# A change to a kernel

A Trainium2 kernel in raw Bass. Each change is traced through the code before it is run; then its result is given, and at the end why.

## The inputs

From the reference program:

~~~python
D_MODEL = 1024
BATCH = 1
SEQ = 1024
DEPTH = 2
GRID_W = 64
HEAD_DIM = 64
N_BRANCH = 4
BRANCH_W = 256
Q_BLOCK = 128
ROPE_THETA = 10000.0
EPS = 1e-6
NEG_INF = -1e30
MLA_HEADS = 4
MLA_Q_LORA = 256
MLA_KV_LORA = 128
MLA_NOPE = 64
MLA_ROPE = 32
MLA_V = 64
GQA_HEADS = 4
GQA_KV_HEADS = 2
DIL_PATTERNS = ((128, 1), (512, 4), (2048, 16))
DIL_GROUPS = 3
DIL_HEADS = 4
WIN_HEADS = 4
WIN_KV_HEADS = 2
WIN_HALF = 128
WIN_BLOCK = 128
T5_BUCKETS = 32
T5_MAX_DIST = 1024
T5_HEADS = DIL_GROUPS * DIL_HEADS + WIN_HEADS
IN_WIDTHS = (
    MLA_Q_LORA, MLA_KV_LORA, MLA_ROPE,
    GQA_HEADS * HEAD_DIM, GQA_KV_HEADS * HEAD_DIM, GQA_KV_HEADS * HEAD_DIM,
    DIL_GROUPS * DIL_HEADS * HEAD_DIM, DIL_GROUPS * DIL_HEADS * HEAD_DIM, DIL_GROUPS * DIL_HEADS * HEAD_DIM,
    WIN_HEADS * HEAD_DIM, WIN_KV_HEADS * HEAD_DIM, WIN_KV_HEADS * HEAD_DIM,
    N_BRANCH * BRANCH_W,
    N_BRANCH * D_MODEL,
)
IN_WIDTH = sum(IN_WIDTHS)
_drawn_inputs = setup_inputs
def setup_inputs(seed: int = 0) -> dict:
    key = jax.random.key(seed)
    ks = jax.random.split(key, 16)
    f32 = jnp.float32
    def nrm(k, shape, scale):
        return jax.random.normal(k, shape, f32) * scale
    def gain(k, shape):
        return 1.0 + 0.05 * jax.random.normal(k, shape, f32)
    return {
        "x": nrm(ks[0], (BATCH, SEQ, D_MODEL), 1.0),
        "norm_g": gain(ks[1], (DEPTH, D_MODEL)),
        "w_in": nrm(ks[2], (DEPTH, D_MODEL, IN_WIDTH), D_MODEL ** -0.5),
        "mla_q_norm_g": gain(ks[3], (DEPTH, MLA_Q_LORA)),
        "mla_kv_norm_g": gain(ks[4], (DEPTH, MLA_KV_LORA)),
        "w_mla_q_up": nrm(ks[5], (DEPTH, MLA_Q_LORA, MLA_HEADS * (MLA_NOPE + MLA_ROPE)), MLA_Q_LORA ** -0.5),
        "w_mla_kv_up": nrm(ks[6], (DEPTH, MLA_KV_LORA, MLA_HEADS * (MLA_NOPE + MLA_V)), MLA_KV_LORA ** -0.5),
        "gqa_q_norm_g": gain(ks[7], (DEPTH, HEAD_DIM)),
        "gqa_k_norm_g": gain(ks[8], (DEPTH, HEAD_DIM)),
        "win_sink": nrm(ks[9], (DEPTH, WIN_HEADS), 0.5),
        "t5_table": nrm(ks[10], (T5_BUCKETS, T5_HEADS), 0.2),
        "w_branch": nrm(ks[11], (DEPTH, N_BRANCH, BRANCH_W, D_MODEL), BRANCH_W ** -0.5),
        "w_out": nrm(ks[12], (DEPTH, D_MODEL, D_MODEL), D_MODEL ** -0.5),
        "final_norm_g": gain(ks[13], (D_MODEL,)),
    }
def setup_inputs(seed=0):
    import zlib
    import numpy as np
    out = dict(_drawn_inputs(seed))
    spreads = {}
    factors = {'norm_g': 6.371,
     'mla_q_norm_g': 8.0,
     'mla_kv_norm_g': 8.0,
     'gqa_q_norm_g': 8.0,
     'gqa_k_norm_g': 8.0,
     'win_sink': 8.0,
     't5_table': 4.069}
    for name, (base, spread) in spreads.items():
        noise = np.random.default_rng([zlib.crc32(name.encode()), seed]).standard_normal(out[name].shape)
        drawn = base * np.exp(spread * noise) if base else spread * noise
        out[name] = jnp.asarray(drawn.astype(out[name].dtype))
    for name, factor in factors.items():
        out[name] = (out[name] * factor).astype(out[name].dtype)
    return out
~~~

## The kernel

This version passes the check below. Parts that the changes do not touch are left out, as marked.

~~~python
from contextlib import ExitStack
import numpy as np
import concourse.bass as bass
from concourse import mybir
F32 = mybir.dt.float32
F32R = mybir.dt.float32r
ALU = mybir.AluOpType
ACT = mybir.ActivationFunctionType
AX = mybir.AxisListType
P = 128
S = 1024
D = 1024
DEPTH = 2
ST = S // P
KC = D // P
HALF = 512
NB = 4
BW = 256
BC = BW // P
HD = 64
HEADS = 4
# ... lines 22 to 54 left out
def shape_constants():
# ... lines 56 to 58 left out
    for kind, ((half, dilation), stride) in enumerate(zip(PATTERNS + ((WIN, 1),), STRIDES + (1,))):
        onehot[t5_bucket(off * stride), kind, np.arange(TOEP)] = 1.0
        seen = (off * stride % dilation == 0) & (np.abs(off * stride) <= half * dilation)
# ... lines 62 to 82 left out
    def inc(self, ins, sem, n=1):
        ins.then_inc(sem, n)
        self.total[sem] = self.total.get(sem, 0) + n
# ... lines 86 to 93 left out
def build(nc, x, norm_g, w_in, q_norm_g, kv_norm_g, w_q_up, w_kv_up, gqa_q_g, gqa_k_g, win_sink,
          t5_table, w_branch, w_out, final_g, c_onehot, c_mask, c_rope_a, c_rope_b, c_ident,
          out):
    with ExitStack() as ctx:
# ... lines 98 to 160 left out
        yn = rows_buf[:, 0:2 * BW].rearrange("p (b c) -> p b c", b=2)
# ... lines 162 to 211 left out
        ps = ctx.enter_context(nc.psum_tensor("ps", [P, 8, HALF], F32))
# ... lines 213 to 229 left out
        w_hi = sem("w_hi")
        w_split = sem("w_split")
# ... lines 232 to 259 left out
        stack_twice = sem("stack_twice")
        stack_rest = sem("stack_rest")
# ... lines 262 to 269 left out
        o_freed_dve = sem("o_freed_dve")
# ... lines 271 to 296 left out
        mid_sems = raw_in + x_in + [w_hi, w_split, tok_used, xh_set, xl_set]
# ... lines 298 to 305 left out
        tiles = []
# ... lines 307 to 319 left out
        units = []
        o_counts = {"dve": 0, "act": 0}
        def unit(q, k, bias, chunks, who, **more):
# ... lines 323 to 326 left out
            bank = ps[:, s % 2 * w:(s % 2 + 1) * w, :].rearrange("p b n -> p (b n)")
# ... lines 328 to 340 left out
        branches = []
        for n in range(NB):
# ... lines 343 to 358 left out
                b["passes"].append(dict(tiles=t, units=(u0, len(units))))
# ... lines 360 to 368 left out
                b["passes"].append(dict(tiles=t, units=(u0, len(units))))
            elif n == 2:
                for g, r in enumerate(STRIDES):
                    L = S // r
                    table_g = bias_mid if g == 1 else biasb
                    for hp in range(2):
# ... lines 375 to 382 left out
                        place = {w[:2]: i for i, w in enumerate(windows)}
# ... lines 384 to 403 left out
                        b["passes"].append(dict(tiles=t, units=(u0, len(units)), g=g, hp=hp, windows=windows))
# ... lines 405 to 419 left out
                b["passes"].append(dict(tiles=t, units=(u0, len(units)), windows=[(0, P * j, P) for j in range(ST)]))
# ... lines 421 to 448 left out
        def plan_units(u0, u1, y_by_tile, passes=()):
# ... lines 450 to 463 left out
        def dense_steps(b):
# ... lines 465 to 470 left out
            def tiles_of(s):
                count, more = divmod(s + 1 - u0, HEADS * at_once)
                return range((count - 1) * at_once, count * at_once) if begun(s) and more == 0 else range(0)
# ... lines 474 to 508 left out
        fill_bank, fill_freed_at = [], []
        tile_used_at = {}
        merges = toks = silus = copies = rests = 0
        fill_kind, fill_copy = [], []
        for b in branches:
# ... lines 514 to 516 left out
            for p in steps:
                tt = b["gate_tiles"] if p is b else p["tiles"]
                p["gate_fill" if p is b else "fill"] = len(fill_bank)
                for j, t in enumerate(tt):
                    for _ in range(2):
# ... lines 522 to 526 left out
                        kind = "gate" if p is b else ("kqv"[j] if n == 2 else "kqqv"[j])
# ... lines 528 to 553 left out
        def stack_at(p, kind, j, e):
            if "g" in p:
                if kind == "q":
                    return cq_stack[p["hp"]][:, e, :], cq_stack[p["hp"]][:, e, :]
                return ck_stack[p["hp"]][e][:, 0, :], ck_stack[p["hp"]][e][:, 1, :]
            if kind == "q":
                return bq_stack[:, 2 * e + j - 1, :], bq_stack[:, 2 * e + j - 1, :]
            return bk_stack[:, e, 0, :], bk_stack[:, e, 1, :]
        def fill_tokens(p, half):
            if "g" not in p:
                return lambda a: a[:, half * HALF:(half + 1) * HALF], lambda bank: bank
            r = STRIDES[p["g"]]
            w = HALF // r
            return (lambda a: a.rearrange("p (c l) -> p l c", c=r)[:, half * w:(half + 1) * w, :],
                    lambda bank: bank.rearrange("p (l c) -> p l c", c=r))
# ... lines 569 to 578 left out
        def _(sp):
# ... lines 580 to 589 left out
            with sp.Fori(0, DEPTH) as l:
# ... lines 591 to 601 left out
                def load_tile(t):
                    source, parts, branch, kk = tiles[t]
                    if t >= 2:
                        sp.wait_ge(w_split, t - 1)
# ... lines 606 to 618 left out
                for t in branches[0]["tok_tiles"][:2]:
# ... lines 620 to 630 left out
                for t in branches[0]["tok_tiles"][2:]:
# ... lines 632 to 640 left out
                for b in branches[:2]:
                    for t in b["gate_tiles"] + (branches[1]["tok_tiles"] if b["n"] == 0 else []) + b["merge_tiles"]:
                        load_tile(t)
                dilated, windowed = branches[2:]
# ... lines 645 to 650 left out
                for i, p in enumerate(dil_passes):
# ... lines 652 to 654 left out
                    for t in p["tiles"]:
                        load_tile(t)
                windowed_tiles = windowed["passes"][0]["tiles"] + windowed["gate_tiles"]
# ... lines 658 to 684 left out
        def _(pe):
            pe.wait_ge(consts_in, 16 * 3)
            pe.wait_ge(table_negated, 1)
            for kind in range(4):
                pe.matmul(ps[0:HEADS, kind, :], table[:, kind * HEADS:(kind + 1) * HEADS], onehot[:, kind, :],
                          start=True, stop=True).then_inc(toep_made, 1)
            pe.wait_ge(fold_set, 1)
            with pe.Fori(0, DEPTH) as l:
# ... lines 693 to 701 left out
                def by_channel(dst, t, half, ks=range(KC), act=None):
                    toks = slice(half * HALF, (half + 1) * HALF)
# ... lines 704 to 712 left out
                def wait_fill(f):
                    if fill_bank[f] in fill_bank[:f]:
                        before = f - 1 - fill_bank[:f][::-1].index(fill_bank[f])
                        pe.wait_ge(*fill_freed_at[before])
                def fill(f, t, half):
                    wait_fill(f)
                    inc(by_channel(ps[:, fill_bank[f], :], t, half), fill_ready)
                def one_product(dst, t, half, m, ks=range(KC), act=None):
                    i, form = divmod(m, 3)
                    k = ks[i]
                    toks = slice(half * HALF, (half + 1) * HALF)
# ... lines 724 to 727 left out
                def fills_part(f0, tt, m0, m1):
                    for m in range(m0, min(m1, 2 * len(tt) * FILL_MMS)):
                        j, i = divmod(m, FILL_MMS)
                        t, f = tt[j // 2], f0 + j
                        if i == 0:
                            pe.wait_ge(w_split, t + 1)
# ... lines 734 to 737 left out
                def value_transposes(p, v):
                    g, idx, rows = p["v_groups"][v]
                    if v == 0:
                        pe.wait_ge(*fill_freed_at[p["fill"] + (5 if "g" in p else 7)])
                    wait_tbank(pe, g)
                    for i, wi in enumerate(idx):
                        ins = pe.transpose(ps[0:rows, 4 + g % 2, i * P:(i + 1) * P],
                                           window_tokens(p["windows"][wi], STRIDES[p["g"]] if "g" in p else 1),
                                           ident[:, :])
                    inc(ins, t_ready)
                def wait_operands(p):
# ... lines 749 to 754 stand in the diff
                    mms = 3 * WSLOT
                    for m in range(m0, m1):
                        h, i = divmod(m, mms)
                        t = branches[2]["merge_tiles"][h // 2]
                        count = 4 * KC + h
                        if i == 0:
                            pe.wait_ge(w_split, t + 1)
                            if h:
                                pe.wait_ge(sig_set, count)
                        if i == FILL_MMS and h:
                            pe.wait_ge(mg_done, count)
# ... lines 766 to 771 left out
                def tok_step(t, kk, st, bank, w):
                    toks = slice(st * P, (st + 1) * P)
                    dst = ps[:, bank, 0:w]
# ... lines 775 to 782 left out
                def tok_product(tt, w, enter, ready, banks=range(ST), ahead=0, kks_ahead=2):
                    for kk, t in enumerate(tt):
                        pe.wait_ge(w_split, t + 1)
# ... lines 786 to 792 left out
                tok_a = branches[0]["tok_tiles"]
                for st in range(ST):
                    if st >= ST - AHEAD:
                        ahead = st - (ST - AHEAD)
                        pe.wait_ge(xl_set, ahead + 1)
                        for kk in range(2):
                            pe.wait_ge(w_split, tok_a[kk] + 1)
# ... lines 800 to 808 left out
                def logits(s):
                    u = units[s]
                    for c in range(0, u["k"].shape[1], HALF):
                        w = min(HALF, u["k"].shape[1] - c)
                        rest = u.get("k_rest")
                        dst = u["product_at"][:, c:c + w]
                        ins = pe.matmul(dst, u["q"], u["k"][:, c:c + w], start=True, stop=rest is None)
                        if rest is not None:
                            ins = pe.matmul(dst, u["q"], rest[:, c:c + w], start=False, stop=True)
                    inc(ins, lg_ready)
                def transposes(s):
                    pe.wait_ge(exp_done, s + 1)
                    for g, chunks in units[s]["groups"]:
                        wait_tbank(pe, g)
                        for i, (m, c0, _) in enumerate(chunks):
# ... lines 824 to 826 left out
                def values(s, u0):
                    nonlocal pg
                    u = units[s]
                    if s - 2 >= u0:
                        v = units[s - 2]
                        pe.wait_ge(o_freed_dve if v["who"] == "dve" else o_freed_act, v["o_count"])
                    n, total = 0, len(u["chunks"])
                    for g, chunks in u["groups"]:
                        who, count = tgroups[g]
                        pe.wait_ge(t_freed_dve if who == "dve" else t_freed_act, count)
                        for i, (m, _, v) in enumerate(chunks):
# ... lines 838 to 842 left out
                def merge_gate_ahead(b, i):
                    t = b["merge_tiles"][i // 2]
                    pe.wait_ge(w_split, t + 1)
                    inc(by_channel(ps[:, i, :], t, i % 2), gates_ahead)
                def transposes_part(s, part):
                    pe.wait_ge(exp_done, s + 1)
                    g, chunks = units[s]["groups"][part]
                    wait_tbank(pe, g)
                    for i, (m, c0, _) in enumerate(chunks):
                        ins = pe.transpose(ps[0:m, 4 + g % 2, i * P:(i + 1) * P],
                                           units[s]["prob"][:, c0:c0 + m], ident[:, :])
                    inc(ins, t_ready)
                def dense_attention(b):
# ... lines 856 to 861 stand in the diff
                            logits(s)
                        if paired(s - 4):
                            pair = (s - 4) // 2
                            pe.wait_ge(pair_emptied, pair + 1)
# ... lines 866 to 874 stand in the diff
                            u = units[s - 3]
                            if begun(s - 7):
                                pe.wait_ge(o_freed_dve, units[s - 7]["o_count"])
                            pe.wait_ge(t_freed_dve, tgroups[u["groups"][-1][0]][1])
                            for j, (_, _, v) in enumerate(u["chunks"]):
                                for rest in range(2):
                                    ins = pe.matmul(u["product"], v, pair_probs((s - 3) // 2, rest, j),
                                                    start=j == 0 and rest == 0, stop=j == ST - 1 and rest == 1)
                            inc(ins, pair_ready)
                        if begun(s - 1):
                            transposes_part(s - 1, 0)
                        if 0 <= s - u1 < 4:
                            i = s - u1
                            pe.wait_ge(exp_done, u1)
                            if b["n"] == 0:
                                pe.wait_ge(w_split, branches[1]["tok_tiles"][0] + 1)
                                tok_step(branches[1]["tok_tiles"][0], 0, i, i, HALF)
                            else:
                                merge_gate_ahead(b, i)
                    for v in units[u1 - 2:u1]:
                        pe.wait_ge(o_freed_dve, v["o_count"])
                def y_transposes(g, y):
                    wait_tbank(pe, g)
                    for c in range(BC):
                        ins = pe.transpose(ps[:, 4 + g % 2, c * P:(c + 1) * P], y[:, c * P:(c + 1) * P], ident[:, :])
                    inc(ins, t_ready)
# ... lines 901 to 906 left out
                for b in branches:
# ... lines 908 to 913 left out
                    for i, t in enumerate(b["gate_tiles"] if n == 1 else []):
                        pe.wait_ge(w_split, t + 1)
                        for half in range(2):
                            pe.wait_ge(mg_done, merged - 3 + 2 * i + half)
                            fill(f + 2 * i + half, t, half)
                    if n == 3:
                        for j, t in enumerate(p["tiles"][:3]):
                            pe.wait_ge(w_split, t + 1)
                            for half in range(2):
                                fill(p["fill"] + 2 * j + half, t, half)
                        for st in range(ST):
                            pe.wait_ge(yn_set, st // 4 + 1)
                            y_transposes(branches[2]["y"][st], yc[:, st // 4, st % 4, :])
                    f = p["fill"]
                    for j, t in enumerate(p["tiles"]):
                        if n == 3 and j < 3:
                            continue
                        pe.wait_ge(w_split, t + 1)
                        for half in range(2):
                            if n == 2 and j < 2:
                                pe.wait_ge(mg_done, merged - 3 + 2 * j + half)
                            fill(f + 2 * j + half, t, half)
                    if n == 3:
                        for i, t in enumerate(b["gate_tiles"]):
                            pe.wait_ge(w_split, t + 1)
                            for half in range(2):
                                fill(b["gate_fill"] + 2 * i + half, t, half)
# ... lines 941 to 979 left out
                    if n < 2:
# ... lines 981 to 984 left out
                        pe.wait_ge(*fill_freed_at[p["fill_end"] - 1])
# ... lines 986 to 994 left out
                    if n >= 2:
                        for s in range(u0, u1 + ly):
# ... lines 997 to 1009 left out
                            if n == 2 and s < u1:
                                if i < len(b["passes"][k]["v_groups"]):
                                    value_transposes(b["passes"][k], i)
                                if k + 1 < len(b["passes"]):
                                    after = b["passes"][k + 1]
                                    fills_part(after["fill"], after["tiles"], PART * i, PART * (i + 1))
# ... lines 1016 to 1022 left out
                            if n != 2 and u0 <= s - ly < u1 and units[s - ly]["head"] == HEADS - 1:
                                v = units[s - ly]
                                pe.wait_ge(o_freed_dve, v["o_count"])
                                y_transposes(next(y), yn[:, v["st"] % 2, :])
                        for v in units[u1 - 2:u1]:
                            pe.wait_ge(o_freed_dve if v["who"] == "dve" else o_freed_act, v["o_count"])
# ... lines 1029 to 1038 left out
                    if n == 0:
                        tok_product(branches[1]["tok_tiles"], 512, lambda kk, st: None, tok_ready, ahead=4, kks_ahead=1)
                        pe.wait_ge(tok_freed, 2 * ST)
                        pe.wait_ge(v_rest, 2 * ST)
                    for i, t in enumerate(b["merge_tiles"]):
                        pe.wait_ge(w_split, t + 1)
                        for half in range(2):
# ... lines 1046 to 1057 left out
                            if n == 0 and i >= 4:
                                st = 2 * (i - 4) + half
                                pe.wait_ge(rope_set, ST + st + 1)
                                for g, heads in zip(branches[1]["prep"][st], (range(4), range(4, 6))):
                                    wait_tbank(pe, g)
                                    for j, h in enumerate(heads):
                                        twice = b_out[:, h, :, :].rearrange("p x c -> p (x c)")
                                        ins = pe.transpose(ps[:, 4 + g % 2, j * P:(j + 1) * P], twice, ident[:, :])
# ... lines 1066 to 1081 left out
        def _(act):
# ... lines 1083 to 1089 left out
            with act.Fori(0, DEPTH) as l:
                inc = counts.inc
                chain = Chain(act, act_chain, counts)
                def empty_group(g, dst, src, scale=1.0):
                    act.wait_ge(t_ready, g + 1)
                    inc(act.activation(dst, src, ACT.Copy, scale=scale), t_freed_act)
                for s in range(ST + 2):
                    if s < ST:
                        if s >= 2:
                            act.wait_ge(xt_ready, s - 1)
                        inc(act.activation(prob[:, s % 2, :], acc_x[:, s, :], ACT.Copy, scale=rstd[:, s:s + 1]), xn_set)
                    if 0 <= s - 2:
                        st = s - 2
                        act.wait_ge(xg_set, st + 1)
                        inc(act.activation(xh[:, :, st * P:(st + 1) * P], xg[:, st % 2, :, :], ACT.Copy), xh_set)
                pg = 0
                def exps(s, u0):
# ... lines 1107 to 1120 left out
                    if u.get("sink"):
                        i = s - branches[3]["passes"][0]["units"][0]
# ... lines 1123 to 1125 left out
                def dilated_out(s):
# ... lines 1127 to 1129 left out
                    inc(act.activation(cst[:, i, u["e"], 0:HD], u["o"], ACT.Copy), o_freed_act)
                    if u["e"] == 0:
                        return
                    act.wait_ge(o_freed_act, u["o_count"])
# ... lines 1134 to 1140 left out
                for st in range(ST):
                    act.wait_ge(tok_ready, st + 1)
                    inc(act.activation(araw[:, st, :], ps[:, A_BANKS[st], 0:A_W], ACT.Copy), tok_freed)
                def empty_fill(p, j, n):
                    f = p["fill"] + j
                    j, half = divmod(j, 2)
                    kind = fill_kind[f]
                    act.wait_ge(fill_ready, f + 1)
                    bank = ps[:, fill_bank[f], :]
                    if kind == "v":
                        inc(act.activation(vT[:, half * HALF:(half + 1) * HALF], bank, ACT.Copy), fill_freed)
                        return
                    place, seen = fill_tokens(p, half)
                    for e in range(2):
                        own = slice(e * HD, (e + 1) * HD)
# ... lines 1156 to 1167 stand in the diff
                    empty_group(g, dst[0:rows, idx[0]:idx[0] + len(idx), :],
                                ps[0:rows, 4 + g % 2, 0:len(idx) * P].rearrange("p (t c) -> p t c", c=P))
                def merge_gate(count, bank, dst, ring):
                    act.wait_ge(mg_ready, count + 1)
                    if count % 16 >= ring:
                        act.wait_ge(mg_done, count + 1 - ring)
                    inc(act.activation(dst, ps[:, bank, :], ACT.Sigmoid), sig_set)
                def silu_sigmoid(b, j):
                    f = b["gate_fill"] + j
# ... lines 1177 to 1182 left out
                def merged_high(k):
                    act.wait_ge(mg_done, 6 * KC + 2 * k + 2)
                    inc(act.activation(xh[:, k, :], acc_m[:, k, :], ACT.Copy), xh_set)
                def split_high(n):
                    act.wait_ge(t_freed_dve, tgroups[branches[n]["y"][-1]][1])
                    for half in range(2):
                        toks = slice(half * HALF, (half + 1) * HALF)
                        inc(act.activation(yh[:, :, toks], gs[:, :, toks], ACT.Copy), yh_set)
                merged = 0
                for b in branches:
# ... lines 1193 to 1199 left out
                    if n == 2:
                        for j in range(2 * len(p["tiles"])):
# ... lines 1202 to 1215 left out
                    if n == 0:
                        for s in range(1, ST + 4):
# ... lines 1218 to 1220 left out
                            if s - 1 < ST:
# ... lines 1222 to 1226 left out
                                act.activation(a_qn[:, i % 2, 0:HEADS, :],
                                               ps[:, 6, 0:HEADS * QA].rearrange("p (h c) -> p h c", h=HEADS),
                                               ACT.Copy)
                                act.activation(a_qn[:, i % 2, HEADS, NOPE:QA], araw[:, i, 3 * P:3 * P + ROPE],
                                               ACT.Copy)
                                act.activation(a_kn[:, i % 2, :, 0:NOPE], heads[:, :, 0:NOPE], ACT.Copy)
                                inc(act.activation(va[:, i, :, 0:HD], heads[:, :, NOPE:], ACT.Copy), up_freed)
# ... lines 1234 to 1244 left out
                    if n < 2:
                        def high_part(x, part):
                            g = units[x]["groups"][part][0]
                            act.wait_ge(t_ready, g + 1)
                            inc(act.activation(pt_slots[:, x % SLOTS, 0, 4 * part:4 * part + 4, :],
                                               ps[:, 4 + g % 2, :].rearrange("p (j t) -> p j t", t=P), ACT.Copy), pt_high)
                        for s, begun, paired, _ in dense_steps(b):
# ... lines 1252 to 1255 left out
                            if paired(s - 3):
# ... lines 1257 to 1260 left out
                                inc(act.activation(pair_out[:, pair % 2, :], units[s - 3]["product"], ACT.Copy),
# ... lines 1262 to 1264 left out
                    if n >= 2:
                        for s in range(u0, u1 + lv):
# ... lines 1267 to 1288 left out
                            if after:
                                for j in range(2 * len(after["tiles"])):
                                    if i == emptied_in(j):
                                        empty_fill(after, j, n)
                    if n == 2:
                        for half in range(2):
                            act.wait_ge(dil_diff, half + 1)
                            inc(act.activation(d_exp, d_arg, ACT.Exp), dil_exp)
                            if half == 0:
                                for j in range(2):
                                    empty_fill(branches[3]["passes"][0], j, 3)
# ... lines 1300 to 1303 left out
                    if n == 0:
                        for st in range(ST):
                            act.wait_ge(tok_ready, ST + st + 1)
                            act.activation(b_rows[st], ps[:, st, 0:BW + P], ACT.Copy)
                            inc(act.activation(vb[st][:, :, 0:HD], ps[:, st, BW + P:].rearrange("p (h c) -> p h c", h=2),
                                               ACT.Copy), tok_freed)
                    act.wait_ge(yl_set, 2 * (n + 1))
                    for i in range(2 * KC):
# ... lines 1312 to 1316 left out
                        if n == 0 and i >= KC:
                            st = i - KC
                            for g, high in zip(branches[1]["prep"][st], (bq_stack, bk_stack[:, :, 0, :])):
                                act.wait_ge(t_ready, g + 1)
                                c = high.shape[1]
                                inc(act.activation(high[:, :, st * P:(st + 1) * P],
                                                   ps[:, 4 + g % 2, 0:c * P].rearrange("p (c t) -> p c t", c=c),
                                                   ACT.Copy), stack_high)
# ... lines 1325 to 1337 left out
            for st in range(ST):
                if st >= 2:
                    act.wait_ge(fin_done, st - 1)
                act.activation(fin_x[:, st % 2, :], acc_x[:, st, :], ACT.Copy, scale=rstd[:, st:st + 1]).then_inc(fin_scaled, 1)
        @block.vector
        def _(dve):
# ... lines 1344 to 1352 left out
            with dve.Fori(0, DEPTH) as l:
# ... lines 1354 to 1361 left out
                for s in range(ST + 1):
# ... lines 1363 to 1372 left out
                    if 0 <= s - 1:
                        st = s - 1
                        toks = slice(st * P, (st + 1) * P)
                        dve.wait_ge(xh_set, st + 1)
                        dve.wait_ge(xg_set, st + 1)
                        inc(dve.tensor_tensor(xl[:, :, toks], xg[:, st % 2, :, :], xh[:, :, toks].bitcast(F32),
                                              ALU.subtract), xl_set)
                pg = 0
                powers = 0
                def rsqrt_mean(n):
                    nonlocal powers
# ... lines 1384 to 1409 left out
                def outputs(s):
                    u = units[s]
                    dve.wait_ge(exp_done, s + 1)
                    if u.get("sink"):
                        i = s - branches[3]["passes"][0]["units"][0]
# ... lines 1415 to 1418 left out
                    inc(dve.tensor_scalar(yn[:, u["st"] % 2, h * HD:(h + 1) * HD], u["o"],
                                          rs[:, s % U_MAX:s % U_MAX + 1], None, ALU.mult), o_freed_dve)
                def gated(g, st):
                    toks = slice(st * P, (st + 1) * P)
                    dve.wait_ge(t_ready, g + 1)
                    inc(dve.tensor_tensor(gs[:, :, toks],
                                          ps[:, 4 + g % 2, 0:BC * P].rearrange("p (c t) -> p c t", c=BC),
                                          gs[:, :, toks], ALU.mult), t_freed_dve)
# ... lines 1427 to 1437 left out
                rsqrt_mean(2 * ST)
                def silu(b, j):
                    c, half = divmod(j, 2)
                    toks = slice(half * HALF, (half + 1) * HALF)
                    dve.wait_ge(silu_set, b["n"] * 2 * BC + j + 1)
                    inc(dve.tensor_tensor(gs[:, c, toks], ps[:, fill_bank[b["gate_fill"] + j], :], gs[:, c, toks],
                                          ALU.mult), silu_done)
                def stack_rests(p, f):
                    j, half = divmod(f - p["fill"], 2)
# ... lines 1447 to 1458 stand in the diff
                        dve.wait_ge(stack_high, base + e + 1)
                        if kind == "q":
# ... lines 1461 to 1469 stand in the diff
                    inc(dve.tensor_tensor(xl[:, k, :], acc_m[:, k, :], xh[:, k, :].bitcast(F32), ALU.subtract), xl_set)
                def merge_product(count, i, bank, sg):
                    c, half = divmod(i, 2)
                    dst = acc_m[:, c, half * HALF:(half + 1) * HALF]
                    dve.wait_ge(sig_set, count + 1)
                    if count < 2 * KC:
                        inc(dve.tensor_tensor(dst, ps[:, bank, :], sg, ALU.mult), mg_done)
                    else:
                        step(dve.tensor_tensor(sg, ps[:, bank, :], sg, ALU.mult))
                        inc(dve.tensor_tensor(dst, dst, sg, ALU.add), mg_done)
                merged = 0
                for b in branches:
# ... lines 1482 to 1485 left out
                    if n == 0:
# ... lines 1487 to 1492 left out
                        for s in range(ST + 4):
# ... lines 1494 to 1529 left out
                            if 0 <= s - 1 < ST:
# ... lines 1531 to 1533 left out
                                inc(dve.tensor_tensor(va[:, i, :, HD:], values, va[:, i, :, 0:HD].bitcast(F32),
                                                      ALU.subtract), v_rest)
                    u0, u1 = b["span"]
                    if n == 3:
                        dve.wait_ge(bias_in[3], 16 * HEADS)
                    y = iter(b["y"])
                    lt, lv, ly = lags(u0)
                    def rest_part(x, part):
                        g = units[x]["groups"][part][0]
                        dve.wait_ge(pt_high, 2 * x + part + 1)
                        slot, some = x % SLOTS, slice(4 * part, 4 * part + 4)
                        inc(dve.tensor_tensor(pt_slots[:, slot, 1, some, :],
# ... lines 1546 to 1558 stand in the diff
                            rest_part(s - 1, 0)
                    if n == 2:
                        for f in range(b["passes"][0]["fill"], b["passes"][0]["fill_end"]):
                            stack_rests(b["passes"][0], f)
                    if n >= 2:
                        for s in range(u0, u1 + ly):
                            if n == 2 and s < u1 and (s - u0) % 32 == 0:
                                dve.wait_ge(bias_in[(s - u0) // 32], 16 * HEADS)
                            if s < u1:
# ... lines 1568 to 1586 left out
                            if n != 2 and u0 <= s - ly < u1 and units[s - ly]["head"] == HEADS - 1:
                                gated(next(y), units[s - ly]["st"])
# ... lines 1589 to 1592 left out
                            if n == 2 and k + 1 < len(b["passes"]):
                                after = b["passes"][k + 1]
                                for j in range(2 * len(after["tiles"])):
                                    if i == emptied_in(j):
                                        stack_rests(after, after["fill"] + j)
# ... lines 1598 to 1601 left out
                    if n == 2:
                        windowed = branches[3]["passes"][0]
                        for half in range(2):
# ... lines 1605 to 1611 left out
                            for g in range(GROUPS):
                                ins = dve.tensor_tensor(d_arg4[:, g], d_min, field(g, HD), ALU.subtract)
# ... lines 1614 to 1632 left out
                            if half == 0:
                                for f in range(windowed["fill"], windowed["fill"] + 2):
                                    stack_rests(windowed, f)
                        for st in range(ST):
                            gated(b["y"][st], st)
                        for f in range(windowed["fill"] + 2, windowed["fill"] + 6):
                            stack_rests(windowed, f)
                    for half in range(2):
                        toks = slice(half * HALF, (half + 1) * HALF)
                        dve.wait_ge(yh_set, 2 * n + half + 1)
                        inc(dve.tensor_tensor(yl[:, :, toks], gs[:, :, toks], yh[:, :, toks].bitcast(F32),
                                              ALU.subtract), yl_set)
# ... lines 1645 to 1647 left out
                    if n == 0:
                        for st in range(ST):
                            dve.wait_ge(tok_freed, ST + st + 1)
                            inc(dve.tensor_tensor(vb[st][:, :, HD:], ps[:, st, BW + P:].rearrange("p (h c) -> p h c", h=2),
                                                  vb[st][:, :, 0:HD].bitcast(F32), ALU.subtract), v_rest)
                    for i in range(2 * KC):
# ... lines 1654 to 1664 left out
                        if n == 0 and c >= 4:
                            for st in (2 * (c - 4) + half,):
# ... lines 1667 to 1670 left out
                                rows = heads(b_rows[st])
                                step(dve.tensor_tensor(
                                    rows, rows, rstd[:, 6 * st:6 * st + 6].unsqueeze(2).to_broadcast([P, 6, HD]), ALU.mult))
                                for a, lo, hi in ((0, 0, 4), (1, 4, 6)):
                                    chain.add(dve.tensor_tensor(
                                        rows[:, lo:hi, :], rows[:, lo:hi, :],
                                        gqg[:, a, :].unsqueeze(1).to_broadcast([P, hi - lo, HD]), ALU.mult))
                                chain.settle()
                                chain.add(dve.tensor_tensor(
                                    heads(b_cos), rows, rope_b[:, st, 0, :].unsqueeze(1).to_broadcast([P, 6, HD]), ALU.mult))
                                for x1 in range(2):
                                    for a in range(2):
                                        at = a * 32 + x1 * 16
                                        of = a * 32 + (1 - x1) * 16
                                        chain.add(dve.tensor_tensor(
                                            heads(b_sin)[:, :, at:at + 16], rows[:, :, of:of + 16],
                                            rope_b[:, st, 1, at:at + 16].unsqueeze(1).to_broadcast([P, 6, 16]), ALU.mult))
                                chain.settle()
                                if st >= 1:
                                    dve.wait_ge(t_ready, branches[1]["prep"][st - 1][1] + 1)
# ... lines 1691 to 1698 left out
                        if n == 0 and c >= 4:
                            st = i - KC
                            gq, gk = branches[1]["prep"][st]
                            toks = slice(st * P, (st + 1) * P)
                            dve.wait_ge(stack_high, 2 * st + 1)
                            rest = bq_stack[HD:, :, toks]
                            inc(dve.tensor_tensor(rest, ps[HD:, 4 + gq % 2, :].rearrange("p (c t) -> p c t", c=HEADS),
                                                  rest.bitcast(F32), ALU.subtract), t_freed_dve)
                            dve.wait_ge(stack_high, 2 * st + 2)
                            inc(dve.tensor_tensor(bk_stack[:, :, 1, toks],
                                                  ps[:, 4 + gk % 2, 0:2 * P].rearrange("p (c t) -> p c t", c=2),
                                                  bk_stack[:, :, 0, toks].bitcast(F32), ALU.subtract), t_freed_dve)
# ... lines 1711 to 1731 left out
        def _(pool):
# ... lines 1733 to 1735 left out
            with pool.Fori(0, DEPTH) as l:
                inc = counts.inc
                highs = 0
                ahead_tiles = branches[1]["merge_tiles"][:2] + branches[3]["merge_tiles"][:1]
                def split(t):
                    nonlocal highs
                    source, parts, branch, kk = tiles[t]
# ... lines 1743 to 1746 left out
                    elif t - 2 in ahead_tiles:
                        pool.wait_ge(gates_ahead, 2 * ahead_tiles.index(t - 2) + 2)
                        parts = [tuple(a[:, t % 2, k, 0:w] for a in (wraw, wh, wl))
                                 for k in (slice(0, KC), slice(KC, WSLOT))]
                    else:
                        parts = [tuple(a[:, t % 2, 0:WSLOT if branch is not None else KC, 0:w] for a in (wraw, wh, wl))]
                    for i, (raw, high, rest) in enumerate(parts):
                        if t == out_tiles[1]:
                            pool.wait_ge(gates_done, 1)
                        elif t >= 2 and i == len(parts) - 1:
                            pool.wait_ge(*tile_used_at[t - 2])
                        highs += 1
                        inc(pool.tensor_copy(high, raw), w_hi)
                        pool.wait_ge(w_hi, highs)
                        ins = pool.tensor_tensor(rest, raw, high.bitcast(F32), ALU.subtract)
                    inc(ins, w_split)
# ... lines 1763 to 1770 stand in the diff
                        power(1, 0, 6 * ST)
                def clear(sems):
                    for s in sems:
                        if s in counts.total:
                            pool.wait_ge(s, counts.total[s])
                    for s in sems:
                        pool.sem_clear(s)
                pool.wait_ge(xh_set, ST + KC)
# ... lines 1779 to 1793 left out
def kernel(**inputs):
# ... lines 1795 to 1799 left out
    for name, a in given + list(shape_constants().items()):
        arrays[f"in_{name}_dram"] = a
        args.append(nc.dram_tensor(f"in_{name}_dram", a.shape, mybir.dt.from_np(a.dtype), kind="ExternalInput").ap())
    args.append(nc.dram_tensor("out_0_dram", (1, S, D), F32, kind="ExternalOutput").ap())
# ... lines 1804 to 1806 left out
~~~

## The check

Each version is built for the chip and then run in the instruction-level simulator with its race detector on. The run must end, and the outputs must be finite and agree with the reference within bounds. A version can fail by a data race, a semaphore race, a deadlock, NaN or inf, wrong values, a read of memory that it has not written, or a refusal by the build. The simulator fills memory that was never written with NaN and refuses most reads of bytes that still belong to an earlier tile. The race detector takes semaphore waits and drains, with what follows from them, as order. Queue order serves between TensorE's matmuls and transposes, except in the row-tile case below; on another engine it does not order a compute instruction's write after an earlier compute instruction's read, whatever the distance. It also counts as data races, when nothing orders them, two engines on one PSUM bank and 32-partition quadrant, reads included; two matmuls from different row tiles of one tiling mode into one bank and quadrant; and two Pool instructions in which different Q7 cores both read or both write the same 16 partitions, the cores being counted from each operand's start partition. A wait on an engine's compute instruction covers its earlier compute instructions. Most reads of SBUF or PSUM bytes last written under another tensor's name are refused, padding included.

## Change 1, to the kernel above

~~~diff
--- before.py
+++ after.py
@@ -749,6 +749,7 @@
                     if "g" not in p:
                         pe.wait_ge(t_freed_act, tgroups[p["v_groups"][-1][0]][1])
                     pe.wait_ge(*fill_freed_at[p["fill"] + (3 if "g" in p else 5)])
+                    pe.wait_ge(stack_twice, 4 * fill_copy[p["fill"] + 1][2])
                     if p is branches[2]["passes"][0]:
                         pe.wait_ge(*fill_freed_at[p["fill"] + 5])
                 def merge_part(m0, m1):
@@ -856,6 +857,9 @@
                     u0, u1 = b["span"]
                     y = iter(b["y"])
                     for s, begun, paired, tiles_of in dense_steps(b):
+                        for st in tiles_of(s - 6):
+                            pe.wait_ge(o_freed_dve, units[s - 6]["o_count"])
+                            y_transposes(next(y), yn[:, st % 2, :])
                         if begun(s):
                             if s - 2 >= u0:
                                 pe.wait_ge(exp_done, s - 1)
@@ -866,9 +870,6 @@
                             for e, v in enumerate(pair_units(pair)):
                                 inc(pe.matmul(units[v]["o"], pair_out[:, pair % 2, e * P:(e + 1) * P],
                                               fold[:, :], start=True, stop=True), pv_done)
-                        for st in tiles_of(s - 6):
-                            pe.wait_ge(o_freed_dve, units[s - 6]["o_count"])
-                            y_transposes(next(y), yn[:, st % 2, :])
                         if begun(s - 2):
                             transposes_part(s - 2, 1)
                         if paired(s - 3):
@@ -1156,12 +1157,6 @@
                         high = stack_at(p, kind, j, e)[0]
                         inc(act.activation(place(high[own, :]), seen(bank[own, :]), ACT.Copy,
                                            scale=-SCALE if kind == "q" else 1.0), stack_high)
-                    if kind == "k":
-                        for e in range(2):
-                            own, other = slice(e * HD, (e + 1) * HD), slice((1 - e) * HD, (2 - e) * HD)
-                            high = stack_at(p, kind, j, e)[0]
-                            ins = act.activation(place(high[other, :]), seen(bank[own, :]), ACT.Copy)
-                        inc(ins, stack_twice)
                 def empty_values(p, v, n):
                     g, idx, rows = p["v_groups"][v]
                     dst = cv[p["hp"]] if n == 2 else bv
@@ -1447,12 +1442,10 @@
                     kind = fill_kind[f]
                     if kind == "v":
                         return
-                    _, count, twice = fill_copy[f]
+                    _, count, _ = fill_copy[f]
                     place, seen = fill_tokens(p, half)
                     bank = ps[:, fill_bank[f], :]
                     base = STACKS_B + 2 * (count - 1)
-                    if kind == "k":
-                        dve.wait_ge(stack_twice, twice)
                     for e in range(2):
                         own, other = slice(e * HD, (e + 1) * HD), slice((1 - e) * HD, (2 - e) * HD)
                         high, rest = stack_at(p, kind, j, e)
@@ -1461,9 +1454,8 @@
                             ins = dve.scalar_tensor_tensor(place(rest[other, :]), seen(bank[own, :]), -SCALE,
                                                            place(high[own, :].bitcast(F32)), ALU.mult, ALU.subtract)
                             continue
-                        for rows in (own, other):
-                            ins = dve.tensor_tensor(place(rest[rows, :]), seen(bank[own, :]),
-                                                    place(high[own, :].bitcast(F32)), ALU.subtract)
+                        ins = dve.tensor_tensor(place(rest[own, :]), seen(bank[own, :]),
+                                                place(high[own, :].bitcast(F32)), ALU.subtract)
                     inc(ins, stack_rest)
                 def merged_rest(k):
                     dve.wait_ge(xh_set, ST + k + 1)
@@ -1546,13 +1538,13 @@
                                               ps[:, 4 + g % 2, :].rearrange("p (j t) -> p j t", t=P),
                                               pt_slots[:, slot, 0, some, :].bitcast(F32), ALU.subtract), t_freed_dve)
                     for s, begun, paired, tiles_of in dense_steps(b) if n < 2 else []:
+                        for st in tiles_of(s - 6):
+                            gated(next(y), st)
                         if begun(s):
                             maxima(s, u0)
                         if paired(s - 5):
                             outputs(s - 6)
                             outputs(s - 5)
-                        for st in tiles_of(s - 6):
-                            gated(next(y), st)
                         if begun(s - 2):
                             rest_part(s - 2, 1)
                         if begun(s - 1):
@@ -1763,8 +1755,25 @@
                 def power(i, lo, hi):
                     pool.wait_ge(var_set, i + 1)
                     inc(pool.tensor_tensor(rstd[:, lo:hi], var[:, lo:hi], halfpow[:, lo:hi], ALU.pow), rstd_set)
+                twices = 0
+                def keys_twice(p):
+                    nonlocal twices
+                    pool.wait_ge(w_split, splits)
+                    for f in range(p["fill"], p["fill"] + 2):
+                        pool.wait_ge(*fill_freed_at[f])
+                        place, _ = fill_tokens(p, f - p["fill"])
+                        for e in range(2):
+                            own, other = slice(e * HD, (e + 1) * HD), slice((1 - e) * HD, (2 - e) * HD)
+                            for a in stack_at(p, "k", 0, e):
+                                inc(pool.tensor_copy(place(a[other, :]), place(a[own, :])), stack_twice)
+                                twices += 1
+                                pool.wait_ge(stack_twice, twices)
+                twice_after = {p["tiles"][0] + (2 if "g" in p else 3): p for b in branches[2:] for p in b["passes"]}
                 for t in range(len(tiles)):
                     split(t)
+                    splits = t + 1
+                    if t in twice_after:
+                        keys_twice(twice_after[t])
                     if t == branches[0]["gate_tiles"][0]:
                         power(0, 0, 2 * ST)
                     if t == branches[0]["merge_tiles"][4]:
~~~

### Trace

1. The diff, hunk by hunk.
- PE `wait_operands`: adds a wait on `stack_twice` for `4 * fill_copy[p["fill"] + 1][2]`.
- PE `dense_attention`: moves the `tiles_of(s - 6)` block (wait on `o_freed_dve`, `y_transposes` of `yn` into banks 4/5) ahead of `logits(s)` and the `pv_done` matmuls.
- ACT `empty_fill`: drops the copies of key highs into the `other` rows and the increment of `stack_twice`.
- DVE `stack_rests`: drops the wait on `stack_twice`; key rests go to `own` rows only.
- DVE dense loop: moves `gated` ahead of `maxima(s)` and `outputs(s - 6)`, `outputs(s - 5)`.
- Pool: `keys_twice` waits on `w_split` and `fill_freed_at[f]`, then copies `a[own, :]` to `a[other, :]` in `ck_stack`/`bk_stack`, one `stack_twice` increment and wait per copy, placed by `twice_after`.

2. The new count on `stack_twice`. Each `keys_twice` runs 2 fills × 2 values of `e` × 2 arrays = 8 increments. Before the change ACT gave one increment per key fill, and DVE waited for `twice`, so the third field counts key fills: 2, 4, ..., 12 at the second key fill of the six dilated passes, 14 for the windowed pass. Times 4 this gives 8, 16, ..., 48, 56. Pool reaches 8 after pass 0, 32 after pass 3 and 56 after the windowed pass. The counts agree. Each increment is followed by `pool.wait_ge(stack_twice, twices)`, so a value names one copy only.

3. Placement on Pool. For a dilated pass with first tile t0, `keys_twice` follows `split(t0 + 2)`, the v tile. That split waits on `tile_used_at[t0]`, the key tile's fills, which precede `wait_operands` on PE. `keys_twice` waits on `fill_freed_at` of both key fills. Does freeing them need a split later than t0 + 2? `fills_part` for this pass needs only `w_split` up to t0 + 3, which `split(t0 + 2)` supplies. For the windowed pass the key is t0 + 3, the fourth tile of "kqqv". PE reaches `y_transposes(branches[2]["y"][st], ...)` after tiles 0 to 2, and DVE runs the two key `stack_rests` at `half == 0`. Neither needs the gate tiles split afterwards. No cycle arises from these waits.

4. The moved dense block, run by hand. `tiles_of(x)` is non-empty when `x + 1 - u0` is a multiple of `HEADS * at_once`. `at_once` is set in left-out lines; take 1 and u0 = 0. Then x = 3, 7, ..., 31, so the block fires at s = 9, 13, ..., 37. PE at s = 9 waits for `o_freed_dve` at `units[3]["o_count"]`. DVE produces it in `outputs(s - 6)`/`outputs(s - 5)` under `paired(s - 5)`. `pair = (s - 4) // 2` under `paired(s - 4)` and `pair_probs((s - 3) // 2, ...)` for `units[s - 3]` fit `paired(x)` for the second unit of a pair, x odd. So `outputs(2)`, `outputs(3)` run at DVE step s = 8, one step before `gated` at s = 9. Was `gated` moved ahead of the output it depends on? At s = 9, `paired(4)` is false, so `outputs(3)` lies in step 8 and stays ahead.

5. Possible cycle in that block. DVE step 8 needs `maxima(8)`, hence PE `logits(8)` from PE step 8, and `pv_done` for pair 1, issued at PE step 7 (`paired(3)`). `rest_part(6, 1)` and `rest_part(7, 0)` need PE step 8 transposes. All precede PE step 9. PE step 9 now opens with `y_transposes`, whose `wait_tbank` needs groups freed in DVE step 8. DVE step 9 opens with `gated`, waiting on `t_ready` from that transpose. The same holds at s = 21. No wait points forward.

6. Group numbering. `t_ready` and `t_freed_dve` count in group order. The y group still comes after `transposes_part(s - 2, 0)` of the previous step and before `transposes_part(s - 2, 1)`, on both PE and DVE. Between the old and new positions PE issues no `t_ready` increment, and `outputs` increments `o_freed_dve`, not `t_freed_dve`. `maxima` is left out. On the printed lines the counts keep their order. The `pv_done` matmuls lost no wait, because the moved `o_freed_dve` wait now comes earlier on the same queue.

7. Waits removed with the ACT block. The removed DVE wait kept DVE reads of the bank from overlapping ACT's second reads. ACT still reads `bank[own, :]` for e = 0 (partitions 0 to 63) and e = 1 (64 to 127). DVE waits on `stack_high` at `base + e + 1` and reads the same rows. ACT on e = 1 may overlap DVE on e = 0, in quadrants 2, 3 against 0, 1. The Trainium skill, "PSUM — Partial Sum Buffer", states that different quadrants of one bank may be accessed together. Bank safety holds.

8. Producers of what Pool reads. High `own` rows come from ACT, rest `own` rows from DVE. `fill_freed_at` is filled in left-out lines; since the last reader of a key bank is `stack_rests`, its `stack_rest` increment covers DVE's earlier writes and, through `stack_high`, ACT's. The final `ins` in `stack_rests` is still the e = 1 subtraction. Write-after-read on `other` rows: those fills were freed after ACT overwrote the same stack, which the earlier code already ordered behind PE's prior logits. Pool inherits that order through `fill_freed_at`.

9. Legality of the copy. Both operands are SBUF, so the PSUM ban on GpSimd does not apply. Source starts at partition 0 and destination at 64, or the reverse, each 64 partitions. The stacks carry a type read through `.bitcast(F32)`; `pool.tensor_copy(high, raw)` already writes such a type, but here the input is unbitcast as well. The Trainium skill, "GPSIMD Engine Reference", says a core works on its own 16 partitions for ordinary compute; whether the builder accepts shifted start partitions on Pool, it does not say. This remains an open risk, not a finding.

10. Neighbours on Pool. With cores counted from the operand's start, for e = 0 core 0 reads partitions 0 to 15 and writes 64 to 79; for e = 1 core 0 reads 64 to 79 and writes 0 to 15. `split` instructions use core 4 on 64 to 79. These are different cores on the same partitions, so order is required. Before the first copy, `pool.wait_ge(w_split, splits)` covers the last split and all earlier Pool work. Between copies and after the last copy, `pool.wait_ge(stack_twice, twices)` orders each one, including against the next `split`. `power` precedes later splits that a `w_split` wait covers.

11. Clearing. `inc` records the total of 56, and `clear` waits for `counts.total[s]`. PE's last wait on `stack_twice` lies in branch 3, ahead of the merge that Pool awaits through `xh_set` at `ST + KC`. The list of cleared semaphores is left out.

12. Values. Old `other` rows held a rounded copy of `bank[own, :]` and `bank - high[own]`; the new copies duplicate exactly those. The same `place` view is used on both sides.

13. Weighing. No certain fault follows from the printed lines. The riskiest new access is the partition-shifted Pool copy, closed for races by `pool.wait_ge(w_split, splits)` and `pool.wait_ge(stack_twice, twices)`, and for PE by the new wait in `wait_operands`. A build refusal of that copy ranks next, then a race. The version is expected to pass.

Verdict before the run: it passes the check (chance of passing: 72 in 100).

### Result

The version passed the check. It also gave the right result on a Trainium2 chip.

## Why change 1 passed

A near version failed with a data race:

~~~text
RaceCondition: Serialization hazard (Pool instruction with Q7 core 4 writing SBUF partitions 64-79 then Pool instruction with Q7 core 0 writing SBUF partitions 64-79): the earlier instruction is Pool instruction #74 and engine Pool is only synchronized with Pool instructions through #73 when the current instruction issues; two Q7 cores both reading, or both writing, the same 16 SBUF partitions at the same time can corrupt data and hang the Pool engine (seen on trn2 hardware). Make the Pool engine wait for the earlier instruction's completion before it issues the current one.
Earlier instruction:
[cut]
~~~

From that version to this one:

~~~diff
--- before.py
+++ after.py
@@ -750,5 +750,5 @@
                         pe.wait_ge(t_freed_act, tgroups[p["v_groups"][-1][0]][1])
                     pe.wait_ge(*fill_freed_at[p["fill"] + (3 if "g" in p else 5)])
-                    pe.wait_ge(stack_twice, fill_copy[p["fill"] + 1][2])
+                    pe.wait_ge(stack_twice, 4 * fill_copy[p["fill"] + 1][2])
                     if p is branches[2]["passes"][0]:
                         pe.wait_ge(*fill_freed_at[p["fill"] + 5])
@@ -1756,5 +1756,8 @@
                     pool.wait_ge(var_set, i + 1)
                     inc(pool.tensor_tensor(rstd[:, lo:hi], var[:, lo:hi], halfpow[:, lo:hi], ALU.pow), rstd_set)
+                twices = 0
                 def keys_twice(p):
+                    nonlocal twices
+                    pool.wait_ge(w_split, splits)
                     for f in range(p["fill"], p["fill"] + 2):
                         pool.wait_ge(*fill_freed_at[f])
@@ -1763,9 +1766,11 @@
                             own, other = slice(e * HD, (e + 1) * HD), slice((1 - e) * HD, (2 - e) * HD)
                             for a in stack_at(p, "k", 0, e):
-                                ins = pool.tensor_copy(place(a[other, :]), place(a[own, :]))
-                        inc(ins, stack_twice)
+                                inc(pool.tensor_copy(place(a[other, :]), place(a[own, :])), stack_twice)
+                                twices += 1
+                                pool.wait_ge(stack_twice, twices)
                 twice_after = {p["tiles"][0] + (2 if "g" in p else 3): p for b in branches[2:] for p in b["passes"]}
                 for t in range(len(tiles)):
                     split(t)
+                    splits = t + 1
                     if t in twice_after:
                         keys_twice(twice_after[t])
~~~

The weakest place was Pool's new shifted copy, `pool.tensor_copy(place(a[other, :]), place(a[own, :]))`. The deciding rule comes from the check's description and the message: different Q7 cores, counted from each operand's start partition, may not both write or both read the same 16 partitions unordered. For e = 0 the destination starts at 64, so core 0 writes 64-79. `split`, likely on 128-partition tiles, writes 64-79 with core 4.

Between `split(t)` and the first copy the near version had only `pool.wait_ge(*fill_freed_at[f])`, which concerns earlier key fills, and no wait on the completion of that split. Its message names that shape: core 4 writing 64-79, then core 0 writing 64-79, with Pool synchronized only through #73. #74 is likely the subtraction that increments `w_split`, and #73 likely the copy covered by `pool.wait_ge(w_hi, highs)`. `pool.wait_ge(w_split, splits)` closes it.

`pool.wait_ge(stack_twice, twices)` after each copy orders each copy ahead of the next copy or `split`; the last one, with e = 1, has core 0 reading 64-79, which `split` likely reads with core 4; a version without only that wait is not run. Per-copy increments give 8 per pass instead of 2, hence `4 * fill_copy[p["fill"] + 1][2]` on PE.

The chip run of this version was right; the near version on a chip is not run.

The trace in hindsight. Step 10 decided it: it counted cores from the operand's start, found core 0 and core 4 meeting on 64-79, and named `pool.wait_ge(w_split, splits)` and `pool.wait_ge(stack_twice, twices)`. 

Several steps rested on left-out lines or guesses: step 2 inferred the third field of `fill_copy` (8 per pass, 56 over seven passes recounts), step 3 leaned on `tile_used_at`, steps 4 and 5 assumed `at_once` = 1 and the parity of `paired`, step 6 lacked `maxima`, step 8 assumed `fill_freed_at` points at `stack_rest`, step 11 lacked the cleared list. The result settles step 9's doubt: the build accepts the shifted Pool copy, and the chip gave right values.

To carry over. When a change adds a Pool instruction whose operands start at different partitions, count the Q7 cores from each operand's start and check for a completion wait against the Pool instruction before it and the one after it. When the increments per step change, recount every wait on that semaphore.
